# A change to a kernel

A Trainium2 kernel in raw Bass for eight cores. Each change is traced through the code before it is run; then its result is given, and at the end why.

## The inputs

From the reference program:

~~~python
D_MODEL = 1024
BATCH = 8
SEQ = 2048
DEPTH = 2
DEC_BATCH = 128
DEC_SEQ = 8
PAST_LEN = 16384
PAGE_SIZE = 128
LRU_WIDTH = 3 * D_MODEL // 2
LRU_BLOCKS = 8
LRU_BLOCK = LRU_WIDTH // LRU_BLOCKS
LRU_CONV = 4
LRU_C = 8.0
GLA_HEADS = 4
GLA_DK = D_MODEL // (2 * GLA_HEADS)
GLA_DV = D_MODEL // GLA_HEADS
GLA_RANK = 16
GLA_TAU = 16.0
GLA_CHUNK = 64
D_FF = ((8 * D_MODEL // 3 + 127) // 128) * 128
FFN_CONV = 3
NORM_EPS = 1e-6
IN_SIZES = (LRU_WIDTH, LRU_WIDTH, GLA_HEADS * GLA_DK, GLA_HEADS * GLA_DK, GLA_HEADS * GLA_DV,
            GLA_HEADS * GLA_DV, GLA_RANK, D_MODEL, D_MODEL)
N_IN = sum(IN_SIZES)
kernel_name = "hybrid_rglru_gla_convffn_adaln_step"
def setup_inputs(seed: int = 0) -> dict:
    key = jax.random.key(seed)
    ks = iter(jax.random.split(key, 40))
    f32 = jnp.float32
    def nrm(shape, scale=1.0):
        return jax.random.normal(next(ks), shape, f32) * scale
    D = D_MODEL
    a0 = jax.random.uniform(next(ks), (DEPTH, LRU_WIDTH), f32, 0.9, 0.999)
    s = a0 ** (1.0 / LRU_C)
    lam = jnp.log(s) - jnp.log1p(-s)
    return {
        'x_prompt': nrm((BATCH, SEQ, D)),
        'x_sample': nrm((DEC_BATCH, DEC_SEQ, D)),
        'c_prompt': nrm((BATCH, D)),
        'c_sample': nrm((DEC_BATCH, D)),
        'state_lru_h': nrm((DEPTH, DEC_BATCH, LRU_WIDTH)),
        'state_lru_conv': nrm((DEPTH, DEC_BATCH, LRU_CONV - 1, LRU_WIDTH)),
        'state_gla': nrm((DEPTH, DEC_BATCH, GLA_HEADS, GLA_DK, GLA_DV)),
        'state_ffn_conv': nrm((DEPTH, DEC_BATCH, FFN_CONV - 1, D_FF)),
        'ada_w': nrm((DEPTH, D, 6 * D), 0.3 * D ** -0.5),
        'ada_b': nrm((DEPTH, 6 * D), 0.01),
        'norm_mix_g': 1.0 + nrm((DEPTH, D), 0.02),
        'norm_ffn_g': 1.0 + nrm((DEPTH, D), 0.02),
        'w_in': nrm((DEPTH, D, N_IN), D ** -0.5),
        'lru_conv_w': nrm((DEPTH, LRU_CONV, LRU_WIDTH), LRU_CONV ** -0.5),
        'lru_conv_b': nrm((DEPTH, LRU_WIDTH), 0.01),
        'lru_wa': nrm((DEPTH, LRU_BLOCKS, LRU_BLOCK, LRU_BLOCK), LRU_BLOCK ** -0.5),
        'lru_ba': nrm((DEPTH, LRU_WIDTH), 0.01),
        'lru_wx': nrm((DEPTH, LRU_BLOCKS, LRU_BLOCK, LRU_BLOCK), LRU_BLOCK ** -0.5),
        'lru_bx': nrm((DEPTH, LRU_WIDTH), 0.01),
        'lru_lambda': lam,
        'gla_w_lr': nrm((DEPTH, GLA_RANK, GLA_HEADS * GLA_DK), GLA_RANK ** -0.5),
        'gla_b_lr': nrm((DEPTH, GLA_HEADS * GLA_DK), 0.01),
        'gla_norm_g': 1.0 + nrm((DEPTH, GLA_DV), 0.02),
        'w_branch_a': nrm((DEPTH, LRU_WIDTH, D), LRU_WIDTH ** -0.5),
        'w_branch_b': nrm((DEPTH, GLA_HEADS * GLA_DV, D), (GLA_HEADS * GLA_DV) ** -0.5),
        'w_out': nrm((DEPTH, D, D), D ** -0.5),
        'ffn_w_up': nrm((DEPTH, D, 2 * D_FF), D ** -0.5),
        'ffn_conv_w': nrm((DEPTH, FFN_CONV, D_FF), FFN_CONV ** -0.5),
        'ffn_conv_b': nrm((DEPTH, D_FF), 0.01),
        'ffn_w_down': nrm((DEPTH, D_FF, D), D_FF ** -0.5),
        'final_norm_g': 1.0 + nrm((D,), 0.02),
    }
~~~

## The kernel

This version passes the check below. Parts that the changes do not touch are left out, as marked.

~~~python
import numpy as np
from contextlib import ExitStack
import concourse.bass as bass
import concourse.mybir as mybir
from concourse.bass_utils import run_bass_kernel_spmd
F32 = mybir.dt.float32
BF16 = mybir.dt.bfloat16
AF = mybir.ActivationFunctionType
ALU = mybir.AluOpType
MUL, ADD = ALU.mult, ALU.add
NCORES = 8
D = 1024
# ... lines 13 to 18 left out
V_ADAB, V_GMIX, V_GFFN, V_LCW, V_LCB, V_LBA, V_LBX, V_LLAM, V_BLR, V_FCW, V_FCB, V_GFIN, NV = \
    0, 48, 56, 64, 112, 124, 136, 148, 160, 164, 230, 252, 260
GROUPS = [(0, 6, False), (6, 6, False), (12, 4, True)]
# ... lines 22 to 24 left out
BLOCKS = [[(0, 384, 384, 0), (384, 384, 384, 0)],
          [(0, 384, 384, 0), (384, 384, 384, 0)],
          [(0, 256, 256, 0), (256, 384, 256, 128)]]
GN = [768, 768, 640]
# ... lines 29 to 31 left out
    for g3 in range(4):
# ... lines 33 to 41 left out
class Sig:
# ... lines 43 to 47 left out
    def up(self, *key):
        assert key not in self.now, key
        self.n += self.step
        self.now[key] = self.n
        return self.sem, self.step
    def mark(self, *key):
        self.now[key] = self.n
    def at(self, *key):
        if self.book.final:
            return self.sem, self.known[key]
        return self.sem, self.step
class Ring:
    def __init__(self, tiles):
        self.tiles, self.i, self.free, self.place, self.was = tiles, 0, [None] * len(tiles), {}, {}
# ... lines 62 to 67 left out
        self.was[key] = self.free[i]
        self.free[i] = (sig, done)
    def of(self, *key):
        return self.tiles[self.place[key]]
    def before(self, *key):
        was = self.was[key]
        return was and was[0].at(*was[1])
class Banks:
# ... lines 76 to 78 left out
    def take(self, name, key, sig, *done):
        nums = self.RANGES[name]
        i = self.i.get(name, 0)
        self.i[name] = i + 1
        return self.take_bank(nums[i % len(nums)], key, sig, *done)
    def take_bank(self, i, key, sig, *done):
        was, self.free[i] = self.free[i], (sig, done)
        self.place[key] = i
        return self.tiles[i], was and was[0].at(*was[1])
    def of(self, *key):
        return self.tiles[self.place[key]]
# ... lines 90 to 96 left out
def v3(ap2, t):
    return ap2.rearrange("p (j t) -> p j t", t=t)
# ... lines 99 to 106 left out
def program(book):
# ... lines 108 to 140 left out
    with ExitStack() as ctx:
        def sb(name, shape, dt=F32):
            return ctx.enter_context(nc.sbuf_tensor(name, list(shape), dt))
# ... lines 144 to 150 left out
        U = sb("U", (128, 28 * NMAX), BF16)
        yAT = [U[:, 0:12 * n].rearrange("p (c n) -> p c n", n=n) for n in GN]
# ... lines 153 to 162 left out
        atm_t = [sb("atm%d" % i, (128, 512), BF16)[:, :] for i in range(2)]
# ... lines 164 to 179 left out
        vec = [sb("vecs%d" % l, (128, NV)) for l in range(2)]
# ... lines 181 to 203 left out
        wlr = sb("wlr", (16, 512), BF16)
        lhs_t = smpT[:, 0:192].rearrange("p (c s) -> p c s", s=16)
        lcs_t = smpT[:, 192:768].rearrange("p (c s j) -> p c s j", s=16, j=3)
        ONF = ONB[:, :].bitcast(F32)
        fcs_t = ONF[:, 0:704].rearrange("p (c s j) -> p c s j", s=16, j=2)
# ... lines 209 to 215 stand in the diff
        epsc = sb("epsc", (128, 1))
        banks = Banks([ctx.enter_context(nc.psum_tensor("ps%d" % i, [128, 512], F32))[:, :] for i in range(8)])
        konst = sig("konst")
        in_vec, in_c, in_lri, in_wlr = sig("in_vec", 16), sig("in_c", 16), sig("in_lri", 16), sig("in_wlr", 16)
        in_x = [sig("in_x%d" % k, 16) for k in range(8)]
# ... lines 221 to 232 left out
        gla_pe, gla_act, gla_dve, gla_pool = sig("gla_pe"), sig("gla_act"), sig("gla_dve"), sig("gla_pool")
        lru_pe, lru_act, lru_dve, lru_pool = sig("lru_pe"), sig("lru_act"), sig("lru_dve"), sig("lru_pool")
# ... lines 235 to 237 left out
        def smp(g):
            return GROUPS[g][2]
        def ntile(g):
            return GROUPS[g][1] + (1 if smp(g) else 0)
        def unit(u):
            return u // 2, u % 2
# ... lines 244 to 247 left out
        def og_items(g, u):
            if smp(g):
                return [(4 * (u - 2) + cc, b) for cc in range(4) for b in range(2)] if u in (2, 3) else []
            return [(4 * (u % 2) + cc, u // 2 - 1) for cc in range(4)] if 1 < u < 6 else []
# ... lines 252 to 257 left out
        def tiles_at(g, u):
            return TA[g].get(u, [])
        def next_tile(g, u):
            return TA[g].get(u + 1, [])
# ... lines 262 to 278 left out
        kess, atms, ons, kms, qdms = Ring(kes_t), Ring(atm_t), Ring(on_t), Ring(km_t), Ring(qdm_t)
        s0fs = Ring([(s0f_t[i], s0_in[i], s0_out[i]) for i in range(4)])
        s0bs = Ring(s0b_t)
        Ts, Ms, Is, Gs, XCs = Ring(l_t[0:4]), Ring(l_t[4:8]), Ring(l_t[8:12]), Ring(l_t[12:16] + l_t[22:23]), Ring(l_t[16:22])
        xps = Ring([l_t[23][:, 0:192], l_t[23][:, 192:384]])
# ... lines 284 to 409 left out
        def proj(e, out, wv, col0, src, c0, w, kc=8):
# ... lines 411 to 502 left out
        def pe_mods(e, l, hs, name):
            if hs[0] == 0 and l == 0:
                e.wait_ge(*set_act.at("sc"))
            ps, was = banks.take(name, ("mods", l, hs[0]), mod_dve, l, hs[-1])
# ... lines 507 to 590 left out
        def dve_t(e, l, g, which, b, k):
            At = (A1, A2)[which][l]
            c0, w, pw, sw = BLOCKS[g][b]
# ... lines 594 to 602 left out
            if k == 7:
# ... lines 604 to 606 left out
                for k2 in range(8):
# ... lines 608 to 617 left out
                    e.tensor_tensor(out=v3(hT[:, k2, 3 + c0 + pw:3 + c0 + w], 8), in0=t3, in1=bc3(modT[l][:, 24 * which + k2, 1:17], 8),
                                    op=ADD).then_inc(*nrm_dve.up(l, g, which, "hs", k2))
        def act_h(e, l, g, which, b, k):
            c0, w, pw, sw = BLOCKS[g][b]
# ... lines 622 to 633 left out
        def dve_y(e, g, b, k):
# ... lines 635 to 639 left out
            e.scalar_tensor_tensor(out=xs, in0=xs, scalar=vec[1][:, V_GFIN + k:V_GFIN + k + 1], in1=rs[:, :w],
                                   op0=MUL, op1=MUL).then_inc(*nrm_dve.up(1, g, 2, "y", b, k))
# ... lines 642 to 656 left out
        def pe_lr(e, l, g, b):
# ... lines 658 to 661 left out
            ps, was = banks.take("H", ("lr", l, g, b), gla_act, l, g, "lr", b)
# ... lines 663 to 666 left out
        def pe_lg(e, l, g, b, h):
            c0, w = BLOCKS[g][b][0:2]
            ps, was = banks.take("GH"[1 - b], ("lg", l, g, b, h), gla_act, l, g, "e1", b, h)
# ... lines 670 to 675 left out
        def pe_qk(e, l, g, b, h):
            c0, w = BLOCKS[g][b][0:2]
            for name, freed in (("q", "qd"), ("k", "kd")):
# ... lines 679 to 681 left out
                ps, was = banks.take("GH"[1 - b], (name, l, g, b, h), gla_dve, l, g, freed, b, h)
                wait_if(e, was)
                proj(e, ps, slab_k(t, 8, 512), h * 128, hT, 3 + c0, w).then_inc(*gla_pe.up(l, g, name, b, h))
# ... lines 685 to 722 left out
        def dve_cum(e, l, g, b, h):
# ... lines 724 to 728 left out
            e.tensor_tensor_scan(out=gfs.of("cum", l, g, b, h)[:, :w], data0=Rp[:, :w], data1=gfs.of("e1", l, g, b, h)[:, :w], initial=0.0,
                                 op0=MUL, op1=ADD).then_inc(*gla_dve.up(l, g, "cum", b, h))
        def dve_qk(e, l, g, b, h):
            c0, w, pw, sw = BLOCKS[g][b]
            E1, E2 = gfs.of("E1", l, g, b, h), gfs.of("E2", l, g, b, h)
            e.wait_ge(*gla_act.at(l, g, "E2", b, h))
            e.tensor_copy(out=Dt[:, h, c0 // 128:(c0 + pw) // 128], in_=v3(E1[:, :pw], 128)[:, :, 127]).then_inc(*gla_dve.up(l, g, "Dt", b, h))
            if sw:
                e.tensor_copy(out=Ds[:, h, :], in_=v3(E1[:, pw:w], 8)[:, :, 7]).then_inc(*gla_dve.up(l, g, "Ds", h))
            e.wait_ge(*gla_pe.at(l, g, "q", b, h))
            e.scalar_tensor_tensor(out=QD[g][h][:, c0:c0 + w], in0=banks.of("q", l, g, b, h)[:, :w], scalar=float(DK) ** -0.5, in1=E1[:, :w],
                                   op0=MUL, op1=MUL).then_inc(*gla_dve.up(l, g, "qd", b, h))
            K = banks.of("k", l, g, b, h)
# ... lines 742 to 745 left out
            else:
# ... lines 747 to 749 left out
                e.tensor_tensor(out=e3, in0=e3, in1=bc3(Ds[:, h, :], 8), op=MUL).then_inc(*gla_dve.up(l, g, "E3", h))
                e.wait_ge(*gla_dve.at(l, g, "E3", h))
                e.tensor_tensor(out=kee[:, 128 * h:128 * h + 128], in0=K[:, pw:w], in1=E2[:, pw:w], op=MUL).then_inc(*gla_dve.up(l, g, "kd", b, h))
# ... lines 753 to 760 left out
        def pe_v(e, l, g, s, t):
# ... lines 762 to 765 left out
            ps, was = banks.take("HG"[s], ("v", l, g, s, t), gla_act, l, g, "v", s, t)
            wait_if(e, was)
            for k in range(8):
                mm = e.matmul(ps, lhsT=hT[:, k, 3 + t * 128:3 + (t + 1) * 128], rhs=wv[:, k, :], start=k == 0, stop=k == 7)
# ... lines 770 to 773 left out
        def pe_og(e, l, g, items):
            for (c, b) in items:
# ... lines 776 to 779 left out
                ps, was = banks.take("G", ("og", l, g, c, b), gla_act, l, g, "og", c, b)
                wait_if(e, was)
                proj(e, ps, slab_k(t_, 8, 512), c % 4 * 128, hT, 3 + c0, w).then_inc(*gla_pe.up(l, g, "og", c, b))
# ... lines 783 to 788 left out
        def pe_ta(e, l, g, t):
            cs = slice(t * 128, (t + 1) * 128)
            s_tile = t == GROUPS[g][1]
            AT, was = banks.take("G", ("at", l, g, t), gla_dve, l, g, "atm", t)
            wait_if(e, was)
            KT, was = banks.take("G", ("kt", l, g, t), gla_act, l, g, "kes", t)
            wait_if(e, was)
            for h in range(4):
                src = kee[:, 128 * h:128 * h + 128] if s_tile else KD[g][h][:, cs]
# ... lines 798 to 800 left out
            for h in range(4):
                mm = e.matmul(AT[:, 128 * h:128 * h + 128], lhsT=KD[g][h][:, cs], rhs=QD[g][h][:, cs], start=True, stop=True)
            mm.then_inc(*gla_pe.up(l, g, "at", t))
        def act_kes(e, l, g, t):
            wait_if(e, kess.before(l, g, t))
            e.wait_ge(*gla_pe.at(l, g, "kt", t))
            e.copy(out=kess.of(l, g, t), in_=banks.of("kt", l, g, t)[:, 0:256].bitcast(BF16)).then_inc(*gla_act.up(l, g, "kes", t))
        def dve_atm(e, l, g, t):
            wait_if(e, atms.before(l, g, t))
            e.wait_ge(*gla_pe.at(l, g, "at", t))
# ... lines 811 to 827 stand in the diff
                    O, was = banks.take("G", ("o", l, g, t, h // 2), gla_dve, l, g, "on", t, h + 1)
                    wait_if(e, was)
                osl = O[:, (h % 2) * 256:(h % 2) * 256 + 256]
                e.matmul(osl, lhsT=atm[:, 128 * h:128 * h + 128], rhs=vTM[g][:, t, h * 256:(h + 1) * 256], start=True, stop=False)
                if t > 0:
                    e.wait_ge(*gla_pool.at(l, g, "Sb", t - 1, h))
# ... lines 834 to 842 stand in the diff
                    e.wait_ge(*gla_pool.at(l, g, "Sb", t - 1, h))
                elif g > 0:
# ... lines 845 to 851 stand in the diff
        def pool_Sb(e, l, g, t):
            for h in range(4):
                e.wait_ge(*gla_pe.at(l, g, "o", t, h))
                e.wait_ge(*gla_dve.at(l, g, "S", t, h))
                e.tensor_scalar(out=Sbf[l][:, h, :], in0=S32[l][:, h, :], scalar1=Dt[:, h, t:t + 1], scalar2=None, op0=MUL).then_inc(*gla_pool.up(l, g, "Sb", t, h))
        def act_osq(e, l, g, t):
            po = 12 * (t % 2)
            s_tile = t == GROUPS[g][1]
            if t >= 2:
                e.wait_ge(*gla_dve.at(l, g, "on", t - 2, 3))
# ... lines 862 to 880 left out
        def dve_on(e, l, g, t):
            po = 12 * (t % 2)
            on = ons.of(l, g, t)
            wait_if(e, ons.before(l, g, t))
            e.wait_ge(*gla_act.at(l, g, "ors", t))
            for h in range(4):
                if t == GROUPS[g][1]:
                    O = os_t[h]
                else:
                    O = banks.of("o", l, g, t, h // 2)[:, (h % 2) * 256:(h % 2) * 256 + 256]
                e.scalar_tensor_tensor(out=on[:, h * 256:(h + 1) * 256], in0=O, scalar=ssq[:, po + 8 + h:po + 9 + h], in1=gn[l][:], op0=MUL, op1=MUL).then_inc(*gla_dve.up(l, g, "on", t, h))
        def pe_tn(e, l, g, t):
            on = ons.of(l, g, t)
            done = ("yt", l, g, t), gla_dve, l, g, "yB", t
            yps, was = banks.take("G", *done)
            wait_if(e, was)
            ypv = yps.bitcast(BF16).rearrange("p (c t) -> p c t", t=128)
            e.wait_ge(*gla_dve.at(l, g, "on", t, 3))
# ... lines 899 to 901 left out
        def dve_yB(e, l, g, t):
# ... lines 903 to 906 left out
            e.tensor_tensor(out=yb, in0=ypv, in1=yb, op=MUL).then_inc(*gla_dve.up(l, g, "yB", t))
# ... lines 908 to 922 left out
        def pool_sample(e, l, g, h, steps):
            t = GROUPS[g][1]
            kes = kess.of(l, g, t)
            if h == 0 and 0 in steps:
                e.wait_ge(*gla_act.at(l, g, "kes", t))
            if 0 in steps:
                wait_if(e, kms.before(l, h))
                e.tensor_tensor(out=v3(kms.of(l, h), 128), in0=bcm(kes[:, 128 * h:128 * h + 128], 4), in1=bc3(M4[:], 128),
                                op=MUL).then_inc(*gla_pool.up(l, g, "km", h))
# ... lines 932 to 936 left out
        def pe_sample(e, l, g, h, steps):
            t = GROUPS[g][1]
            atm, km, qdm = atms.of(l, g, t), v3(kms.of(l, h), 128), qdms.of(l, h)
            if 0 in steps:
                if h == 0:
                    e.wait_ge(*gla_dve.at(l, g, "atm", t))
# ... lines 943 to 949 left out
            for q in steps:
# ... lines 951 to 956 left out
                KV, was = banks.take("L", ("kvS", l, h, q), gla_dve, l, g, "Ss", h, q)
# ... lines 958 to 973 left out
        def dve_sample(e, l, g, h, steps):
            for q in steps:
                sf, land, _ = s0fs.of(l, h, q)
                KV = banks.of("kvS", l, h, q)
# ... lines 978 to 984 left out
        def pe_xl(e, l, g, u):
            g3, b = unit(u)
# ... lines 987 to 990 left out
            for ci in range(3):
                ps, was = banks.take("X", ("xl", l, g, u, ci), lru_dve, l, g, "conv", u, ci)
                wait_if(e, was)
                proj(e, ps, tiled_view(t, 0, ci, 8), 0, hT, c0, w + 3).then_inc(*lru_pe.up(l, g, "xl", u, ci))
        def pe_gates(e, l, g, u):
            g3, b = unit(u)
            w = BLOCKS[g][b][1]
            ta, _ = slab("xl%d" % g3, l, g)
            tx, _ = slab("gl%d" % g3, l, g)
            wa = ta[:, 3072:3968].rearrange("p (k n) -> p k n", n=128)
            wx = tx[:, 3072:3968].rearrange("p (k n) -> p k n", n=128)
            e.wait_ge(*lru_pool.at(l, g, "xcb", u, 2))
            for ci in range(3):
                c = 3 * g3 + ci
                prs = [(pi - 7 * g3, k - 3 * g3) for pi, (k, m) in enumerate(LRU_PAIRS) if m == c]
                for name, wv, freed in (("r", wa, "tr"), ("i", wx, "ti")):
                    ps, was = banks.take("L", (name, l, g, u, ci), lru_act, l, g, freed, u, ci)
                    wait_if(e, was)
                    for ii, (pi, k) in enumerate(prs):
                        mm = e.matmul(ps[:, :w], lhsT=wv[:, pi, :], rhs=xbs.of("xcb", l, g, u, k)[:, :w], start=ii == 0, stop=ii == len(prs) - 1)
                    mm.then_inc(*lru_pe.up(l, g, name, u, ci))
        def pe_gl(e, l, g, u, chunks):
            g3, b = unit(u)
            c0, w = BLOCKS[g][b][0:2]
            t, landed_ = slab("gl%d" % g3, l, g)
            if b == 0 and 0 in chunks:
                e.wait_ge(*landed_)
            for ci in chunks:
                ps, was = banks.take("L", ("gl", l, g, u, ci), lru_act, l, g, "ge", u, ci)
                wait_if(e, was)
                proj(e, ps, tiled_view(t, 0, ci, 8), 0, hT, 3 + c0, w).then_inc(*lru_pe.up(l, g, "gl", u, ci))
        def act_xs(e, l, g, u):
            g3, b = unit(u)
            c0, w, pw, sw = BLOCKS[g][b]
            if not sw:
                return
            for ci in range(3):
                c = 3 * g3 + ci
                xp3 = xps.of(l, g, u, ci)[:, 0:176].rearrange("p (j t) -> p j t", t=11)
                wait_if(e, xps.before(l, g, u, ci))
                if u == 1 and ci == 0:
                    e.wait_ge(*in_lc.at("lc", l))
                e.copy(out=xp3[:, :, 0:3], in_=lcs_t[:, c, :, :]).then_inc(*lru_act.up(l, g, "halo", u, ci))
                e.wait_ge(*lru_pe.at(l, g, "xl", u, ci))
# ... lines 1035 to 1068 stand in the diff
                wait_if(e, xbs.before("xcb", l, g, u, ci))
                e.wait_ge(*lru_dve.at(l, g, "tap", u, ci, 2))
                e.tensor_copy(out=xbs.of("xcb", l, g, u, ci)[:, :w], in_=XCs.of(l, g, u, ci)[:, :w]).then_inc(*lru_pool.up(l, g, "xcb", u, ci))
        def act_gelu(e, l, g, u, chunks):
            w = BLOCKS[g][u % 2][1]
            if u == 0 and 0 in chunks:
# ... lines 1075 to 1078 left out
            for ci in chunks:
                wait_if(e, Gs.before(l, g, u, ci))
                e.wait_ge(*lru_pe.at(l, g, "gl", u, ci))
                e.activation(out=Gs.of(l, g, u, ci)[:, :w], in_=banks.of("gl", l, g, u, ci)[:, :w],
                             func=AF.Gelu_apprx_tanh).then_inc(*lru_act.up(l, g, "ge", u, ci))
        def act_tanh(e, l, g, u):
            g3, b = unit(u)
            w = BLOCKS[g][b][1]
            dr = der[l]
            for ci in range(3):
                c = 3 * g3 + ci
                for name, done, ring, col in (("r", "tr", Ts, 28), ("i", "ti", Is, 40)):
# ... lines 1091 to 1094 left out
        def act_exps(e, l, g, u, after=None):
            g3, b = unit(u)
# ... lines 1097 to 1099 left out
            for ci in range(3):
                c = 3 * g3 + ci
                T, M = Ts.of(l, g, u, ci), Ms.of(l, g, u, ci)
                wait_if(e, Ms.before(l, g, u, ci))
                e.activation(out=M[:, :w], in_=T[:, :w], func=AF.Exp, scale=dr[:, 12 + c:13 + c], bias=dr[:, 12 + c:13 + c]).then_inc(*lru_act.up(l, g, "em", u, ci))
                e.wait_ge(*lru_act.at(l, g, "em", u, ci))
                e.activation(out=T[:, :w], in_=T[:, :w], func=AF.Exp, scale=dr[:, c:c + 1], bias=dr[:, c:c + 1]).then_inc(*lru_act.up(l, g, "ea", u, ci))
                if after:
                    after(ci)
        def act_sqrt(e, l, g, u):
            w = BLOCKS[g][u % 2][1]
# ... lines 1111 to 1155 stand in the diff
                pe_ss(e, *prev, 1, 7, 4)
            pe_lr(e, l, g, 0)
            pe_xl(e, l, g, 0)
            pe_heads(e, l, g, 0)
            pe_lr(e, l, g, 1)
            pe_xl(e, l, g, 1)
            for u in range(8):
                pe_gl(e, l, g, u, range(1 if og_items(g, u - 1)[3:] and not smp(g) else 0, 3))
# ... lines 1164 to 1170 stand in the diff
                if 0 < u < 7:
                    pe_xl(e, l, g, u + 1)
                for t in next_tile(g, u):
                    pe_ta(e, l, g, t)
                if u == 0:
# ... lines 1176 to 1178 left out
                elif u == 1:
                    for t in range(ntile(g)):
                        pe_v(e, l, g, 1, t)
                pe_og(e, l, g, og_items(g, u)[:3])
                if mods_br(l, g, u):
# ... lines 1184 to 1189 stand in the diff
                if smp(g) and u == 3:
                    pe_ta(e, l, g, GROUPS[g][1])
                for h in heads_s(g, u):
                    pe_sample(e, l, g, h, range(4))
        def act_branches(e, l, g):
# ... lines 1195 to 1208 left out
            for u in range(8):
                if heads_s(g, u - 1):
# ... lines 1211 to 1213 left out
                    for t in tiles_at(g, u):
                        act_osq(e, l, g, t)
                else:
                    act_gelu(e, l, g, u, [0, 1])
                    for t in tiles_at(g, u):
                        act_osq(e, l, g, t)
                    act_gelu(e, l, g, u, [2])
                act_tanh(e, l, g, u)
                for t in tiles_at(g, u):
                    act_ors(e, l, g, t)
# ... lines 1224 to 1239 stand in the diff
                act_og(e, l, g, og_items(g, u))
                for m in GATES[g].get(u, []):
                    act_G(e, l, g, m)
                if smp(g) and u == 3:
                    act_kes(e, l, g, GROUPS[g][1])
            if smp(g):
                act_osq(e, l, g, GROUPS[g][1])
                act_ors(e, l, g, GROUPS[g][1])
        def dve_branches(e, l, g):
            if l == 1:
                for k in range(8):
                    dve_t(e, 1, g, 0, 1, k)
            elif g > 0:
                for k in range(8):
# ... lines 1254 to 1282 stand in the diff
                    dve_atm(e, l, g, GROUPS[g][1])
                for h in heads_s(g, u):
                    dve_sample(e, l, g, h, range(4))
            if smp(g):
                dve_on(e, l, g, GROUPS[g][1])
            for t in TN[g][8]:
                dve_yB(e, l, g, t)
        def pool_branches(e, l, g):
            def put(name):
                src, n = {"v": (dwqv, 4096), "og": (dwqv, 4096), "xl": (dwxl, 3968), "gl": (dwgl, 3968), "ab": (dwab, 2560)}[name[:-1]]
# ... lines 1293 to 1306 left out
            for u in range(1, 8):
                for h in heads_s(g, u - 1):
                    pool_sample(e, l, g, h, range(4, 8))
                for t in tiles_at(g, u):
# ... lines 1311 to 1346 left out
        def sp_branches_out(e, l, g):
            if smp(g):
                e.wait_ge(*lru_dve.at(l, g, "lho", 7, 2))
                e.wait_ge(*lru_act.at(l, g, "lc", 7, 2))
                e.dma_start(out=olhs[l], in_=lhs_t).then_inc(*out_lc.up("h", l))
                e.dma_start(out=olcs[l], in_=lcs_t).then_inc(*out_lc.up("c", l))
                e.wait_ge(*lru_dve.at(l, g, "yA", 7, 2))
# ... lines 1354 to 1358 left out
        def pe_G(e, l, g, m, name="all"):
# ... lines 1360 to 1366 left out
            for b in range(2):
                c0, w = BLOCKS[g][b][0:2]
                for i, x in enumerate("AB"):
                    ps, was = banks.take(name, ("g" + x, l, g, m, b), mrg_act, l, g, x, m, b)
                    wait_if(e, was)
                    proj(e, ps, tiled_view(t, off + 1024 * i, 0, 8), 0, hT, 3 + c0, w).then_inc(*mrg_pe.up(l, g, "g" + x, m, b))
# ... lines 1373 to 1380 left out
        def pe_merge(e, l, g):
# ... lines 1382 to 1385 left out
            for (m, b) in merge_order():
# ... lines 1387 to 1393 left out
                for k in range(12):
                    if m == 0 and k in (0, 9):
                        e.wait_ge(*lru_dve.at(l, g, "yA", (4 if k == 0 else 6) + b, 2))
# ... lines 1397 to 1405 left out
        def act_merge(e, l, g):
            if smp(g):
                for q in range(4, 8):
                    e.wait_ge(*s0fs.of(l, 3, q)[2].at(l, 3, q))
                e.wait_ge(*gla_dve.at(l, g, "on", GROUPS[g][1], 3))
            for m in range(0 if smp(g) else 2, 8):
                act_G(e, l, g, m)
        def dve_merge(e, l, g):
            for (m, b) in merge_order():
                c0, w = BLOCKS[g][b][0:2]
                for x in "AB":
# ... lines 1417 to 1419 left out
                    e.scalar_tensor_tensor(out=gt[:, :w], in0=gt[:, :w], scalar=1.0, in1=banks.of(x, l, g, m, b)[:, :w],
                                           op0=ADD, op1=MUL).then_inc(*mrg_dve.up(l, g, x, m, b))
                e.wait_ge(*mrg_dve.at(l, g, "B", m, b))
                e.tensor_tensor(out=mrgT[g][:, m, c0:c0 + w], in0=gfs.of("gA", l, g, m, b)[:, :w], in1=gfs.of("gB", l, g, m, b)[:, :w],
                                op=ADD).then_inc(*mrg_dve.up(l, g, "add", m, b))
        def pool_merge(e, l, g):
            e.wait_ge(*gla_pe.at(l, g, "oS", 3, 7) if smp(g) else gla_pe.at(l, g, "o", GROUPS[g][1] - 1, 3))
# ... lines 1427 to 1439 left out
        def dve_resid(e, l, g, name, mo, b, gate_off):
            c0, w, pw, sw = BLOCKS[g][b]
            ps = banks.of(name, l, g, mo, b)
# ... lines 1443 to 1447 left out
            if sw:
# ... lines 1449 to 1452 left out
                e.tensor_tensor(out=v3(tmp, 8), in0=v3(ps[:, pw:w], 8), in1=bc3(modT[l][:, gate_off + mo, 1:17], 8), op=MUL).then_inc(*prj_dve.up(l, g, name, "s", mo))
# ... lines 1454 to 1456 left out
        def pe_out(e, l, g):
# ... lines 1458 to 1460 left out
            for b in range(2):
                c0, w = BLOCKS[g][b][0:2]
                for mo in range(8):
                    ps, was = banks.take("out", ("out", l, g, mo, b), prj_dve, l, g, "out", mo, b)
# ... lines 1465 to 1540 left out
        def act_up(e, l, g):
            items = up_items()
            for i in range(len(items) + 1):
                if i < len(items):
                    f, b = items[i]
                    c0, w, pw, sw = BLOCKS[g][b]
                    ps = banks.of("ug", l, g, f, b)
# ... lines 1548 to 1552 left out
                    if sw:
                        xp3 = xps.of("fx", l, g, f)[:, 0:160].rearrange("p (j t) -> p j t", t=10)
# ... lines 1555 to 1567 left out
        def dve_up(e, l, g):
            items = up_items()
            cw = vec[l][:, V_FCW:V_FCW + 66]
            for i in range(len(items) + 2):
                if i < len(items):
                    f, b = items[i]
                    c0, w, pw, sw = BLOCKS[g][b]
                    ps = banks.of("ug", l, g, f, b)
                    cv = gfs.of("cv", l, g, f, b)
                    e.wait_ge(*ffn_act.at(l, g, "xs", f) if sw else ffn_act.at(l, g, "tap", f, b))
                    for j in (1, 0):
                        wj = cw[:, j * 22 + f:j * 22 + f + 1]
# ... lines 1580 to 1582 left out
                        if sw:
                            op.then_inc(*ffn_dve.up(l, g, "tapp", j, f))
                            xp3 = xps.of("fx", l, g, f)[:, 0:160].rearrange("p (j t) -> p j t", t=10)
# ... lines 1586 to 1614 left out
        def pe_dn(e, l, g):
            nn = next_norm(l, g)
            after = dn_sums()
            for (mo, b) in dn_order():
# ... lines 1619 to 1622 left out
                ps, was = banks.take("dn", ("dn", l, g, mo, b), prj_dve, l, g, "dn", mo, b)
# ... lines 1624 to 1835 left out
def kernel(x_prompt, x_sample, c_prompt, c_sample, state_lru_h, state_lru_conv, state_gla, state_ffn_conv,
# ... lines 1837 to 1843 left out
    vec = np.zeros((2, 128, NV), f32)
# ... lines 1845 to 1868 left out
    def retile(wm):
        wm = np.asarray(wm, f32)
        L, K, M = wm.shape
# ... lines 1872 to 1883 left out
    up = retile(ffn_w_up).reshape(2, 22, 2, 128, 1024).transpose(0, 1, 3, 2, 4)
# ... lines 1885 to 1908 left out
        for g, (t0, nt, smp) in enumerate(GROUPS):
# ... lines 1910 to 1936 left out
        for g, (t0, nt, smp) in enumerate(GROUPS):
# ... lines 1938 to 1950 left out
~~~

## The check

Each version is built for the chip and then run in the instruction-level simulator with its race detector on. The run must end, and the outputs must be finite and agree with the reference within bounds. A version can fail by a data race, a semaphore race, a deadlock, NaN or inf, wrong values, a read of memory that it has not written, or a refusal by the build. The simulator fills memory that was never written with NaN and refuses most reads of bytes that still belong to an earlier tile.

## Change 1, to the kernel above

~~~diff
--- before.py
+++ after.py
@@ -209,7 +209,7 @@
         fco_t = ONF[:, 704:1408].rearrange("p (c s j) -> p c s j", s=16, j=2)
         Dt = sb("Dt", (128, 4, 6))
         Ds = sb("Ds", (128, 4, 16))
-        hz = sb("hz", (128, 16))
+        hz = sb("hz", (128, 3, 16))
         ssq = sb("ssq", (128, 24))
         junk = sb("junk", (128, 256), BF16)
         warm = sb("warm", (128, 64))
@@ -811,17 +811,19 @@
             m = maskS if t == GROUPS[g][1] else maskP
             e.tensor_tensor(out=v3(atms.of(l, g, t)[:, :], 128), in0=v3(banks.of("at", l, g, t), 128), in1=bcm(m[:], 4),
                             op=MUL).then_inc(*gla_dve.up(l, g, "atm", t))
-        def pe_tb(e, l, g, t):
-            cs = slice(t * 128, (t + 1) * 128)
-            kes, atm = kess.of(l, g, t), atms.of(l, g, t)
+        def pe_kv(e, l, g, t):
+            kes = kess.of(l, g, t)
             e.wait_ge(*gla_act.at(l, g, "kes", t))
             e.wait_ge(*gla_act.at(l, g, "v", 1, ntile(g) - 1))
             for h in range(4):
                 if h % 2 == 0:
-                    KV, was = banks.take("G", ("kv", l, g, t, h // 2), gla_dve, l, g, "S", t, h + 1)
+                    KV, was = banks.take("X", ("kv", l, g, t, h // 2), gla_dve, l, g, "S", t, h + 1)
                     wait_if(e, was)
                 e.matmul(KV[:, (h % 2) * 256:(h % 2) * 256 + 256], lhsT=kes[:, 128 * h:128 * h + 128], rhs=vTM[g][:, t, h * 256:(h + 1) * 256],
                          start=True, stop=True).then_inc(*gla_pe.up(l, g, "kv", t, h))
+        def pe_o(e, l, g, t):
+            cs = slice(t * 128, (t + 1) * 128)
+            atm = atms.of(l, g, t)
             e.wait_ge(*gla_dve.at(l, g, "atm", t))
             for h in range(4):
                 if h % 2 == 0:
@@ -834,9 +836,9 @@
                 elif g > 0:
                     e.wait_ge(*gla_pool.at(l, g - 1, "Sb", GROUPS[g - 1][1] - 1, h))
                 e.matmul(osl, lhsT=QD[g][h][:, cs], rhs=Sbf[l][:, h, :], start=False, stop=True).then_inc(*gla_pe.up(l, g, "o", t, h))
-        def dve_S(e, l, g, t):
+        def dve_S(e, l, g, t, heads):
             S = S32[l]
-            for h in range(4):
+            for h in heads:
                 KV = banks.of("kv", l, g, t, h // 2)[:, (h % 2) * 256:(h % 2) * 256 + 256]
                 scal = Dt[:, h, t - 1:t] if t > 0 else 1.0
                 if t > 0:
@@ -845,7 +847,7 @@
                     e.wait_ge(*gla_dve.at(l, g - 1, "Sn", h))
                 e.wait_ge(*gla_pe.at(l, g, "kv", t, h | 1))
                 e.scalar_tensor_tensor(out=S[:, h, :], in0=S[:, h, :], scalar=scal, in1=KV, op0=MUL, op1=ADD).then_inc(*gla_dve.up(l, g, "S", t, h))
-            if t == GROUPS[g][1] - 1:
+            if t == GROUPS[g][1] - 1 and 3 in heads:
                 for h in range(4):
                     e.wait_ge(*gla_pool.at(l, g, "Sb", t, h))
                     e.tensor_scalar(out=S[:, h, :], in0=S[:, h, :], scalar1=Dt[:, h, t:t + 1], scalar2=None, op0=MUL).then_inc(*gla_dve.up(l, g, "Sn", h))
@@ -1035,34 +1037,45 @@
                 e.copy(out=xp3[:, :, 3:11], in_=v3(banks.of("xl", l, g, u, ci)[:, 3 + pw:3 + w], 8)).then_inc(*lru_act.up(l, g, "xs", u, ci))
                 e.wait_ge(*lru_act.at(l, g, "xs", u, ci))
                 e.copy(out=lcs_t[:, c, :, :], in_=xp3[:, :, 8:11]).then_inc(*lru_act.up(l, g, "lc", u, ci))
-        def dve_conv(e, l, g, u, chunks=range(3)):
+        def dve_conv(e, l, g, u, ci, j):
             g3, b = unit(u)
             c0, w, pw, sw = BLOCKS[g][b]
-            cw = vec[l][:, V_LCW:V_LCW + 48]
-            for ci in chunks:
-                c = 3 * g3 + ci
-                ps = banks.of("xl", l, g, u, ci)
-                xc = XCs.of(l, g, u, ci)
+            c = 3 * g3 + ci
+            ps, xc = banks.of("xl", l, g, u, ci), XCs.of(l, g, u, ci)
+            wj = vec[l][:, V_LCW + j * 12 + c:V_LCW + j * 12 + c + 1]
+            if j == 3:
                 wait_if(e, XCs.before(l, g, u, ci))
                 if (l, u) == (0, 0) and ci == 0:
                     e.wait_ge(*nrm_dve.at(l, g, 0, "free", 1))
                 e.wait_ge(*(lru_act.at(l, g, "xs", u, ci) if sw else lru_pe.at(l, g, "xl", u, ci)))
-                e.tensor_scalar(out=xc[:, :w], in0=ps[:, 3:3 + w], scalar1=cw[:, 36 + c:37 + c], scalar2=vec[l][:, V_LCB + c:V_LCB + c + 1],
+                e.tensor_scalar(out=xc[:, :w], in0=ps[:, 3:3 + w], scalar1=wj, scalar2=vec[l][:, V_LCB + c:V_LCB + c + 1],
                                 op0=MUL, op1=ADD).then_inc(*lru_dve.up(l, g, "tap", u, ci, 3))
-                for j in range(3):
-                    wj = cw[:, j * 12 + c:j * 12 + c + 1]
-                    e.wait_ge(*lru_dve.at(l, g, "tap", u, ci, j - 1 if j else 3))
-                    op = e.scalar_tensor_tensor(out=xc[:, :pw], in0=ps[:, j:j + pw], scalar=wj, in1=xc[:, :pw], op0=MUL, op1=ADD)
-                    if sw:
-                        xp3 = xps.of(l, g, u, ci)[:, 0:176].rearrange("p (j t) -> p j t", t=11)
-                        xs3 = v3(xc[:, pw:w], 8)
-                        op = e.scalar_tensor_tensor(out=xs3, in0=xp3[:, :, j:j + 8], scalar=wj, in1=xs3, op0=MUL, op1=ADD)
-                    op.then_inc(*lru_dve.up(l, g, "tap", u, ci, j))
+                return
+            e.wait_ge(*lru_dve.at(l, g, "tap", u, ci, j - 1 if j else 3))
+            op = e.scalar_tensor_tensor(out=xc[:, :pw], in0=ps[:, j:j + pw], scalar=wj, in1=xc[:, :pw], op0=MUL, op1=ADD)
+            if sw:
+                xp3 = xps.of(l, g, u, ci)[:, 0:176].rearrange("p (j t) -> p j t", t=11)
+                xs3 = v3(xc[:, pw:w], 8)
+                op = e.scalar_tensor_tensor(out=xs3, in0=xp3[:, :, j:j + 8], scalar=wj, in1=xs3, op0=MUL, op1=ADD)
+            op.then_inc(*lru_dve.up(l, g, "tap", u, ci, j))
+            if j == 2:
                 if sw:
                     if l == 1 and u == 1 and ci == 0:
                         e.wait_ge(*out_p.at("lc", 0))
                     e.tensor_copy(out=LHo[:, c, :], in_=ps[:, pw:pw + 3]).then_inc(*lru_dve.up(l, g, "LHo", u, ci))
                 lru_dve.mark(l, g, "conv", u, ci)
+        def dve_conv_woven(e, l, g, u, on=(), atm=()):
+            two = BLOCKS[g][u % 2][3] > 0
+            for ci, j in ((0, 3), (1, 3), (0, 0), (1, 0) if two else (2, 3)):
+                dve_conv(e, l, g, u, ci, j)
+            for t in on:
+                dve_on(e, l, g, t)
+            for ci, j in ((0, 1), (1, 1), (0, 2), (1, 2)) if two else ((0, 1), (1, 0), (0, 2), (2, 0), (1, 1), (2, 1)):
+                dve_conv(e, l, g, u, ci, j)
+            for t in atm:
+                dve_atm(e, l, g, t)
+            for ci, j in ((2, 3), (2, 0), (2, 1), (2, 2)) if two else ((1, 2), (2, 2)):
+                dve_conv(e, l, g, u, ci, j)
         def pool_xcb(e, l, g, u):
             w = BLOCKS[g][u % 2][1]
             for ci in range(3):
@@ -1111,45 +1124,68 @@
             for ci in range(3):
                 M = Ms.of(l, g, u, ci)
                 e.activation(out=M[:, :w], in_=M[:, :w], func=AF.Sqrt, scale=-1.0, bias=1.0).then_inc(*lru_act.up(l, g, "sq", u, ci))
-        def dve_scan(e, l, g, u, ci):
+        def dve_m1(e, l, g, u, ci):
             g3, b = unit(u)
             c0, w, pw, sw = BLOCKS[g][b]
-            c = 3 * g3 + ci
-            T, M, I_, G, xc = [r.of(l, g, u, ci) for r in (Ts, Ms, Is, Gs, XCs)]
+            T, M, I_ = Ts.of(l, g, u, ci), Ms.of(l, g, u, ci), Is.of(l, g, u, ci)
             e.wait_ge(*lru_act.at(l, g, "sq", u, ci))
             if g == 0 and b == 0:
                 e.memset(M[:, 0:1], 1.0).then_inc(*lru_dve.up(l, g, "one", u, ci))
                 e.wait_ge(*lru_dve.at(l, g, "one", u, ci))
             e.scalar_tensor_tensor(out=M[:, :w], in0=I_[:, :w], scalar=1.0, in1=M[:, :w], op0=ADD, op1=MUL).then_inc(*lru_dve.up(l, g, "m1", u, ci))
-            e.wait_ge(*lru_dve.at(l, g, "m1", u, ci))
-            e.scalar_tensor_tensor(out=M[:, :w], in0=M[:, :w], scalar=0.5, in1=xc[:, :w], op0=MUL, op1=MUL).then_inc(*lru_dve.up(l, g, "m2", u, ci))
-            e.wait_ge(*lru_pool.at(l, g, "xcb", u, ci))
             if sw:
-                a3, b3 = v3(T[:, pw:w], 8), v3(M[:, pw:w], 8)
                 if u == 1 and ci == 0:
                     e.wait_ge(*in_lc.at("lc", l))
-                if (u, ci) != (1, 0):
-                    pu, pc = (u, ci - 1) if ci else (u - 2, 2)
-                    e.wait_ge(*lru_dve.at(l, g, "h1", pu, pc))
-                e.tensor_tensor(out=hz[:], in0=a3[:, :, 0], in1=lhs_t[:, c, :], op=MUL).then_inc(*lru_dve.up(l, g, "h0", u, ci))
+                if u > 1:
+                    e.wait_ge(*lru_dve.at(l, g, "h1", u - 2, ci))
+                e.tensor_tensor(out=hz[:, ci, :], in0=v3(T[:, pw:w], 8)[:, :, 0], in1=lhs_t[:, 3 * g3 + ci, :],
+                                op=MUL).then_inc(*lru_dve.up(l, g, "h0", u, ci))
+        def dve_m2(e, l, g, u, ci):
+            w, pw, sw = BLOCKS[g][u % 2][1:4]
+            T, M = Ts.of(l, g, u, ci), Ms.of(l, g, u, ci)
+            e.wait_ge(*lru_dve.at(l, g, "m1", u, ci))
+            e.scalar_tensor_tensor(out=M[:, :w], in0=M[:, :w], scalar=0.5, in1=XCs.of(l, g, u, ci)[:, :w], op0=MUL,
+                                   op1=MUL).then_inc(*lru_dve.up(l, g, "m2", u, ci))
+            if sw:
                 e.wait_ge(*lru_dve.at(l, g, "h0", u, ci))
-                e.tensor_tensor(out=b3[:, :, 0], in0=b3[:, :, 0], in1=hz[:], op=ADD).then_inc(*lru_dve.up(l, g, "h1", u, ci))
-                e.memset(a3[:, :, 0:1], 0.0).then_inc(*lru_dve.up(l, g, "a0", u, ci))
-                e.wait_ge(*lru_dve.at(l, g, "a0", u, ci))
-                e.tensor_tensor_scan(out=xc[:, pw:w], data0=T[:, pw:w], data1=M[:, pw:w], initial=0.0, op0=MUL, op1=ADD).then_inc(*lru_dve.up(l, g, "scans", u, ci))
+                e.memset(v3(T[:, pw:w], 8)[:, :, 0:1], 0.0).then_inc(*lru_dve.up(l, g, "a0", u, ci))
+        def dve_scan(e, l, g, u, ci):
+            g3, b = unit(u)
+            c0, w, pw, sw = BLOCKS[g][b]
+            c = 3 * g3 + ci
+            T, M, xc = Ts.of(l, g, u, ci), Ms.of(l, g, u, ci), XCs.of(l, g, u, ci)
+            e.wait_ge(*lru_pool.at(l, g, "xcb", u, ci))
             e.wait_ge(*lru_dve.at(l, g, "m2", u, ci))
+            if sw:
+                b3 = v3(M[:, pw:w], 8)
+                e.tensor_tensor(out=b3[:, :, 0], in0=b3[:, :, 0], in1=hz[:, ci, :], op=ADD).then_inc(*lru_dve.up(l, g, "h1", u, ci))
             if b > 0:
                 e.wait_ge(*lru_dve.at(l, g, "hs", u - 1, ci))
             elif g > 0:
                 e.wait_ge(*lru_dve.at(l, g - 1, "hs", u + 1, ci))
             e.tensor_tensor_scan(out=xc[:, :pw], data0=T[:, :pw], data1=M[:, :pw], initial=HS[l][:, c:c + 1],
-                                 op0=MUL, op1=ADD).then_inc(*lru_dve.up(l, g, "scan", u, ci))
+                                 op0=MUL, op1=ADD).then_inc(*lru_dve.up(l, g, "scanp", u, ci))
+            if sw:
+                e.wait_ge(*lru_dve.at(l, g, "h1", u, ci))
+                e.tensor_tensor_scan(out=xc[:, pw:w], data0=T[:, pw:w], data1=M[:, pw:w], initial=0.0, op0=MUL,
+                                     op1=ADD).then_inc(*lru_dve.up(l, g, "scans", u, ci))
+            lru_dve.mark(l, g, "scan", u, ci)
+        def dve_hs(e, l, g, u, ci):
+            g3, b = unit(u)
+            c0, w, pw, sw = BLOCKS[g][b]
+            c = 3 * g3 + ci
+            xc = XCs.of(l, g, u, ci)
             e.wait_ge(*lru_dve.at(l, g, "scan", u, ci))
             e.tensor_copy(out=HS[l][:, c:c + 1], in_=xc[:, pw - 1:pw]).then_inc(*lru_dve.up(l, g, "hs", u, ci))
             if sw:
                 e.tensor_copy(out=lhs_t[:, c, :], in_=v3(xc[:, pw:w], 8)[:, :, 7]).then_inc(*lru_dve.up(l, g, "lho", u, ci))
+        def dve_yA(e, l, g, u, ci):
+            g3, b = unit(u)
+            c0, w = BLOCKS[g][b][0:2]
+            e.wait_ge(*lru_dve.at(l, g, "scan", u, ci))
             e.wait_ge(*lru_act.at(l, g, "ge", u, ci))
-            e.tensor_tensor(out=yAT[g][:, c, c0:c0 + w], in0=xc[:, :w], in1=G[:, :w], op=MUL).then_inc(*lru_dve.up(l, g, "yA", u, ci))
+            e.tensor_tensor(out=yAT[g][:, 3 * g3 + ci, c0:c0 + w], in0=XCs.of(l, g, u, ci)[:, :w], in1=Gs.of(l, g, u, ci)[:, :w],
+                            op=MUL).then_inc(*lru_dve.up(l, g, "yA", u, ci))
         def pe_branches(e, l, g):
             prev = (1, g, 0) if l == 1 else (1, g - 1, 2) if g > 0 else None
             if prev:
@@ -1164,7 +1200,9 @@
                 for h in heads_s(g, u - 1):
                     pe_sample(e, l, g, h, range(4, 8))
                 for t in tiles_at(g, u):
-                    pe_tb(e, l, g, t)
+                    if not og_items(g, u - 1)[3:] or smp(g):
+                        pe_kv(e, l, g, t)
+                    pe_o(e, l, g, t)
                 for t in TN[g].get(u, []):
                     pe_tn(e, l, g, t)
                 pe_gates(e, l, g, u)
@@ -1184,6 +1222,8 @@
                     pe_mods(e, l, [h for h, _ in mods_br(l, g, u)], "L")
                 if og_items(g, u) and not smp(g):
                     pe_gl(e, l, g, u + 1, [0])
+                    for t in next_tile(g, u):
+                        pe_kv(e, l, g, t)
                 pe_og(e, l, g, og_items(g, u)[3:])
                 for m in GATES[g].get(u, []):
                     pe_G(e, l, g, m, "G")
@@ -1224,16 +1264,19 @@
                 act_exps(e, l, g, u, (lambda ci: act_v(e, l, g, 0, 2 + ci)) if u == 0 else None)
                 if 0 < u < 7:
                     act_xs(e, l, g, u + 1)
-                for t in next_tile(g, u):
-                    act_kes(e, l, g, t)
                 if u == 0:
                     for t in range(5, ntile(g)):
                         act_v(e, l, g, 0, t)
                     act_heads(e, l, g, 1)
                 elif u == 1:
+                    for t in next_tile(g, u):
+                        act_kes(e, l, g, t)
                     for t in range(3):
                         act_v(e, l, g, 1, t)
                 act_sqrt(e, l, g, u)
+                if u > 1:
+                    for t in next_tile(g, u):
+                        act_kes(e, l, g, t)
                 if u == 1:
                     for t in range(3, ntile(g)):
                         act_v(e, l, g, 1, t)
@@ -1254,29 +1297,43 @@
                     dve_y(e, g - 1, 1, k)
             def conv_0(h):
                 if h < 3:
-                    dve_conv(e, l, g, 0, [h])
+                    for j in (3, 0, 1, 2):
+                        dve_conv(e, l, g, 0, h, j)
             dve_heads(e, l, g, 0, conv_0)
-            dve_conv(e, l, g, 1)
+            dve_conv_woven(e, l, g, 1)
             dve_heads(e, l, g, 1)
             for u in range(1, 9):
+                dve_m1(e, l, g, u - 1, 0)
+                dve_m1(e, l, g, u - 1, 1)
+                dve_m2(e, l, g, u - 1, 0)
+                dve_m1(e, l, g, u - 1, 2)
+                dve_m2(e, l, g, u - 1, 1)
                 dve_scan(e, l, g, u - 1, 0)
+                dve_m2(e, l, g, u - 1, 2)
                 for h in heads_s(g, u - 1):
                     dve_sample(e, l, g, h, range(4, 8))
                 for t in tiles_at(g, u):
-                    dve_S(e, l, g, t)
+                    dve_S(e, l, g, t, range(2))
+                dve_hs(e, l, g, u - 1, 0)
                 dve_scan(e, l, g, u - 1, 1)
+                dve_yA(e, l, g, u - 1, 0)
+                for t in tiles_at(g, u):
+                    dve_S(e, l, g, t, range(2, 4))
+                dve_hs(e, l, g, u - 1, 1)
+                dve_scan(e, l, g, u - 1, 2)
+                dve_yA(e, l, g, u - 1, 1)
                 if u < 8:
                     for t in TN[g].get(u, []):
                         dve_yB(e, l, g, t)
-                dve_scan(e, l, g, u - 1, 2)
-                for t in tiles_at(g, u):
-                    dve_on(e, l, g, t)
-                for t in next_tile(g, u):
-                    dve_atm(e, l, g, t)
+                dve_hs(e, l, g, u - 1, 2)
+                dve_yA(e, l, g, u - 1, 2)
+                if u < 7:
+                    dve_conv_woven(e, l, g, u + 1, tiles_at(g, u), next_tile(g, u))
+                else:
+                    for t in tiles_at(g, u):
+                        dve_on(e, l, g, t)
                 for h in heads_s(g, u):
                     dve_qdm(e, l, g, h)
-                if u < 7:
-                    dve_conv(e, l, g, u + 1)
                 for h, _ in mods_br(l, g, u):
                     dve_mod(e, l, h)
                 if smp(g) and u == 3:
~~~

### Trace

1. Hunks in order.
 - `hz` grows from (128,16) to (128,3,16): 128 more bytes per partition.
 - `pe_tb` splits into `pe_kv` (banks from "X" instead of "G") and `pe_o`.
 - `dve_S` takes a list of heads.
 - `dve_conv` becomes one tap per call; `dve_conv_woven` interleaves chunks with `dve_on` and `dve_atm`.
 - `dve_scan` splits into `dve_m1`, `dve_m2`, `dve_scan`, `dve_hs`, `dve_yA`; "scan" becomes a mark after `scanp`/`scans`.
 - PE calls `pe_kv` early for some tiles; ACT moves `act_kes` behind `act_sqrt` for u > 1; the DVE unit loop is reordered.

2. Is `pe_kv` issued exactly once per tile? For prompt groups `og_items` has four entries at u = 2..5, so the early call covers tiles of units 3..6. At iteration u the test `not og_items(g, u - 1)[3:] or smp(g)` skips exactly those; units 2 and 7 call it at their start. In group 2 the early call is off and the late one always on. Once each.

3. Bank release for kv: bank pair (0,1) is freed by "S",t,1 and pair (2,3) by "S",t,3. `dve_S` waits `h | 1`, so both matmuls of a bank are finished before VectorE reads it. The Trainium skill's PSUM page makes a TensorE write against a VectorE read of one bank and quadrant a collision; this wait rules it out. The next `xl` in that bank waits for S through `was`.

4. Does moving kv into "X" close a cycle? `pe_xl(u+1)` may wait for S of tile t_u. S is in DVE iteration u, behind `sq` of unit u-1 and kv of t_u, both earlier on their queues. `dve_atm` needs `pe_ta`, which follows `pe_xl(u+1)` and precedes the early kv. No cycle here. The count of X banks is left out; `dve_conv_woven` starts chunk 2 before chunk 0 ends on prompt blocks, which needs three.

5. The `two` branch: `xps` has two tiles, so `act_xs` of chunk 2 waits for a tile that chunk 0 used. The branch finishes (0,2) and (1,2) before (2,3). `dve_on` in between waits for `ors`, which ACT issues before `act_xs(u+1)`. Consistent.

6. Marks: "conv" is taken at j == 2, after tap 2 and any LHo increment, so the marked value covers that chunk. "scan" is marked after `scans` when sw is set. Both use the cumulative `lru_dve` counter. Sound.

7. `hz` and the sample scan: h0 writes `hz[:, ci, :]`, for u > 1 after h1 of (u-2, ci). The a0 memset waits for h0. h1 waits for m2, and `scans` waits for h1, whose value is above a0's. `lhs_t[:, c]` is overwritten by `lho` only after scan. Every read has a writer and a wait.

8. xc's last readers: hs and lho of a chunk precede its yA in issue and count: hs 0, scan 1, yA 0; hs 1, scan 2, yA 1; hs 2, yA 2. The consumers' "yA",...,2 and "lho",7,2 remain the last of their unit.

9. Where did yA(u-1, 0) move? Before, it was the last line of `dve_scan(u-1, 0)`, ahead of `dve_sample(h, range(4, 8))` and of S. Now the queue order is scan 0, m2 2, `dve_sample(4..8)`, S heads 0–1, hs 0, scan 1, yA 0. Does anything that `dve_sample` needs itself need yA(u-1, 0)?

10. Who waits on yA? `Gs = Ring(l_t[12:16] + l_t[22:23])` has five tiles, each last read by `dve_yA`. In (u, ci) order, three per unit, Gs(u,2) stands at 3u+2; five back is 3u-3, which is (u-1, 0). So `act_gelu` for (u,2) has `wait_if(e, Gs.before(l, g, u, ci))` on yA(u-1, 0). The ring's booking lines are left out, but the release cannot soundly precede yA, the reader of G, and the [0, 1] / [2] split in the ordinary ACT branch fits this.

11. Does the prompt case survive that? DVE reaches yA(u-1,0) after S heads 0–1, which needs kv(t_u). PE issues kv behind pe_gl(u) and ahead of anything needing ge(u,2). `pe_gates(u)` may wait for ge(u,2), but it is behind kv. No cycle in groups 0 and 1.

12. The sample case, group 2, at a u with `heads_s(g, u - 1)` nonempty. PE order: `pe_gl(u, range(0, 3))`, then `pe_sample(h, range(4, 8))`, then kv and o. gl takes three "L" banks in turn, released by "ge",u,0..2. `pe_sample` takes "L" once per q, four times. With two L banks b0, b1: gl0→b0, gl1→b1, gl2→b0, kvS4→b1 (waits ge 1), kvS5→b0 (waits ge 2). With three banks kvS6 waits for ge 2; with four, kvS7. This holds whichever bank starts, because the rotation is `i % len(nums)`.

13. Can "L" have five or more? The RANGES line is left out. Eight banks must serve L, X (three, by step 4) and G, where `pe_o` holds two and `pe_tn` a further one while yB precedes on in DVE order. Disjoint ranges leave two for L.

14. The loop: DVE `dve_sample(h, 4..7)` reads the kvS banks and needs PE's kvS of the q that reuses gl(u,2)'s bank. That matmul waits for ge(u,2). ACT's gelu(u,2) waits for yA(u-1,0). yA(u-1,0) is behind `dve_sample` on the same VectorE queue, which the skill's PSUM page calls strict FIFO. Four links close a ring. In the old order yA(u-1,0) was ahead of `dve_sample`, so the ring was open.

15. Could the ACT lines left out in the `heads_s(g, u - 1)` branch avoid it? Whatever their order, gelu(u,2) still needs its Gs tile. u ≥ 1 always has a unit u-1, and its three yA calls all follow `dve_sample` in iteration u.

16. Remaining: `act_kes` behind `act_sqrt` waits only for kt, and sqrt needs gates and exps of the same unit. At u = 1 it stays ahead of `act_v`, so G banks drain. No new operand breaks a placement rule: GpSimd touches no PSUM here, and each scan instruction keeps one PSUM input at most.

17. Weighing: no data race or unwritten read was found. The ring of step 14 depends only on queue order and on bank and tile counts, so it is met on every schedule in group 2 of layer 0. It rests on two unseen facts, the length of "L" and the Gs booking order, both well supported. The forecast is a stop with DVE, PE and ACT waiting on each other.

Verdict before the run: it deadlocks (chance of passing: 13 in 100).

### Result

The version deadlocked.

~~~text
DeadlockException: Deadlock detected!
simulate(): machine quiescent with 5 timeline(s) still parked — deadlock:
  Core 0: PE waits for ACT, ACT waits for DVE, DVE waits for PE.
  Core 0: PE is stuck at I-15481 (EventSemaphore, just before kernel.py:962): lru_act (Sem160) is 668 and must be >= 669. ACT I-26598 (Activation, kernel.py:1095) would add 1, but comes 2 instructions after I-26596, where ACT is stuck; 267 more instructions would add to it.
  Core 0: ACT is stuck at I-26596 (EventSemaphore, just before kernel.py:1095): lru_dve (Sem161) is 1029 and must be >= 1035. DVE I-34805 (TensorCopy, kernel.py:1179) would add 1, but comes 18 instructions after I-34787, where DVE is stuck; 434 more instructions would add to it.
  Core 0: DVE is stuck at I-34787 (EventSemaphore, just before kernel.py:984): gla_pe (Sem155) is 568 and must be >= 569. PE I-15483 (Matmult, kernel.py:962) would add 1, but comes 2 instructions after I-15481, where PE is stuck; 245 more instructions would add to it.
  Core 0: PL is stuck at I-39152 (EventSemaphore, just before kernel.py:858): gla_pe (Sem155) is 568 and must be >= 578. PE I-15483 (Matmult, kernel.py:962) would add 1, but comes 2 instructions after I-15481, where PE is stuck; 245 more instructions would add to it.
  Core 0: SP is stuck at I-39946 (EventSemaphore, just before kernel.py:922): gla_dve (Sem157) is 456 and must be >= 457. DVE I-34789 (TensorScalarPtr, kernel.py:984) would add 1, but comes 2 instructions after I-34787, where DVE is stuck; 191 more instructions would add to it.
~~~

## Trying a fix

Step 14 found this ring. In layer 0, group 2, u = 4, PE awaits `lru_act` 669, ge(4,2); ACT awaits `lru_dve` 1035, yA(3,0); DVE awaits `gla_pe` 569 inside `dve_sample`. The repair must issue that yA before `dve_sample`; its scan is already issued there.

~~~diff
--- before.py
+++ after.py
@@ -1311,4 +1311,5 @@
                 dve_scan(e, l, g, u - 1, 0)
                 dve_m2(e, l, g, u - 1, 2)
+                dve_yA(e, l, g, u - 1, 0)
                 for h in heads_s(g, u - 1):
                     dve_sample(e, l, g, h, range(4, 8))
@@ -1317,5 +1318,4 @@
                 dve_hs(e, l, g, u - 1, 0)
                 dve_scan(e, l, g, u - 1, 1)
-                dve_yA(e, l, g, u - 1, 0)
                 for t in tiles_at(g, u):
                     dve_S(e, l, g, t, range(2, 4))
~~~

The yA call needs only scan(u-1,0) and ge(u-1,0), both earlier work, so gelu(u,2), PE and `dve_sample` can then proceed. Now hs(u-1,0) follows yA(u-1,0), so the XC release no longer counts that read. The later wait for scan(u-1,2) covers it before `dve_conv_woven` rewrites the tile. No buffer grows; a second fault later in group 2 remains possible. Chance of passing: 86 in 100.

The patched version passed the check.

The run confirms that the earlier yA opens the ring, and no second fault appeared; the patched version was not run on a chip. The patch cures the fault. It takes `dve_sample`, `dve_S` heads 0–1, hs 0 and scan 1 out from between scan 0 and yA 0; the new order holds in every group, although groups 0 and 1 lack the ring. The try's account of the XC release rests on left-out `Ring` lines. The try's "must" is too strict: issuing `pe_gl` chunk 2 after `pe_sample` would also take the wait for ge(u,2) out of `pe_sample` (untried).

## Why change 1 failed

In-order queues whose waits form a cycle stop whatever the timing. The rule comes from the code and the skill's pages: ScalarE and VectorE are strict FIFO and matmuls keep program order, so a chip should hang too (not run). In the first kernel yA was the last line of `dve_scan(u - 1, 0)`, ahead of `dve_sample`, so the tile was freed without waiting for that `pe_sample`.

The trace in hindsight. The forecast was right. Step 14 decided it, on step 9's order and step 10's ring count. The bank cases of step 12 recount: with two, three or four banks, kvS5, kvS6 or kvS7 meets the bank of `gl` (u, 2).

Two steps do not match the printed code. Step 16 says that `act_kes` waits only for kt; it also begins with `wait_if(e, kess.before(l, g, t))`. Step 11 puts kv behind `pe_gl(u)`; for units 3 to 6 the early `pe_kv` stands behind chunk 0 alone and ahead of chunks 1 and 2. Neither slip touches the forecast. Step 8's order, hs 0 before yA 0, no longer holds in the patched version.

Steps 10 and 12 rested on left-out lines, the `Ring` booking and the RANGES table. Step 13 is a guess: its bank sum leaves "H" out. The result settles that PE does wait for ACT inside `pe_sample`, and that ACT waits for a DVE count six increments on. The message does not print the layer, group or unit; the try's values for them follow from counting increments. The q follows from counting them too: it is 5. The trace named no second fault, and the patched version showed none.

To carry over. When one engine's work is reordered, take each release that now stands behind a wait it used to precede (here the last read of a ring tile) and follow its waiter through the other queues. If that chain ends at an instruction now ahead of the release on the same in-order queue, the kernel deadlocks.
